# A change to a kernel

A Trainium2 kernel in raw Bass. Each change is traced through the code before it is run; then its result is given, and at the end why.

## The inputs

From the reference program:

~~~python
D_MODEL = 1024
BATCH = 1
SEQ = 256
DEPTH = 2
N_A = DEPTH // 2
N_B = DEPTH - N_A
GLA_HEADS = 4
GLA_QK = D_MODEL // 2
GLA_V = D_MODEL
GLA_HEAD_K = GLA_QK // GLA_HEADS
GLA_HEAD_V = GLA_V // GLA_HEADS
GATE_RANK = 16
GATE_TAU = 16.0
GLA_CHUNK = 64
GLA_IN = 2 * GLA_QK + 2 * GLA_V + GATE_RANK
SB_HEADS = 16
SB_HEAD_DIM = D_MODEL // SB_HEADS
BLOCK_Q = 128
D_FF = 4 * D_MODEL
DEEPNORM_ALPHA = (2.0 * DEPTH) ** 0.25
DEEPNORM_BETA = (8.0 * DEPTH) ** -0.25
LN_EPS = 1e-5
RMS_EPS = 1e-6
HEAD_DIM = 64
N_FOX_HEADS = D_MODEL // (2 * HEAD_DIM)
N_RET_HEADS = D_MODEL // (2 * HEAD_DIM)
FOX_WIDTH = N_FOX_HEADS * HEAD_DIM
RET_WIDTH = N_RET_HEADS * HEAD_DIM
MIX_WIDTH = FOX_WIDTH + RET_WIDTH
D_FF_2 = -(-8 * D_MODEL // (3 * 128)) * 128
CONV_WIDTH = 3
PLE_DIM = 256
Q_BLOCK = 128
RET_CHUNK = 128
ROPE_BASE = 10000.0
NORM_EPS = 1e-6
GN_EPS = 1e-5
IN_SIZES = (FOX_WIDTH, FOX_WIDTH, FOX_WIDTH, N_FOX_HEADS, RET_WIDTH, RET_WIDTH, RET_WIDTH, RET_WIDTH)
def setup_inputs(seed=0):
    out = dict(first_inputs(seed))
    for name, value in second_inputs(seed + 1).items():
        if name != "x":
            out[name + "_2"] = value
    return out
def setup_inputs(seed=0):
    import zlib
    import numpy as np
    out = dict(_drawn_inputs(seed))
    spreads = {}
    factors = {'gla_b_a': 4.48,
     'gla_norm_g': 8.0,
     'forget_bias_2': 25.52,
     'conv_b_2': 8.0,
     'ple_norm_w_2': 5.037}
    for name, (base, spread) in spreads.items():
        noise = np.random.default_rng([zlib.crc32(name.encode()), seed]).standard_normal(out[name].shape)
        drawn = base * np.exp(spread * noise) if base else spread * noise
        out[name] = __import__('jax').numpy.asarray(drawn.astype(out[name].dtype))
    for name, factor in factors.items():
        out[name] = (out[name] * factor).astype(out[name].dtype)
    return out
~~~

## The kernel

This version passes the check below. Parts that the changes do not touch are left out, as marked.

~~~python
import concourse.bass as bass
from concourse import mybir
from contextlib import ExitStack
import numpy as np
S = 256
D = 1024
NT = D // 128
FF = 4096
FF2 = 2816
DEPTH = 2
CW = 2048
N_UP = FF // 256
# ... lines 13 to 15 left out
LN_EPS, RMS_EPS = 1e-5, 1e-6
GN_EPS = LN_EPS
GLA_H, SB_H, FOX_H, RET_H = 4, 16, 8, 8
# ... lines 19 to 35 left out
FREE = dict(gla_in=0, mlp0=12, sb_in=12 + N_UP, mlp1=24 + N_UP, in0=24 + 2 * N_UP, in1=38 + 2 * N_UP)
# ... lines 37 to 41 left out
CONST = dict(ident=0, ones=128, blk=384, tri=512, neg=640, perm=768, scan=896, mask=1152, cos=1536, sin=1792, eps=2048, fold=2050)
NCONST = 2058
def build_program(nc, xT, xtok, lnp, wstream, wa1, wa2, wf, fbias, pT, params, consts, decay, out):
# ... lines 45 to 47 left out
    with ctx:
        def sb(name, shape, dt=f32):
            return ctx.enter_context(nc.sbuf_tensor(name, shape, dt))
        def sem(name):
            return ctx.enter_context(nc.semaphore(name))
        raw = sb("raw", [128, RAW, CW])
        whi = sb("whi", [128, SPLIT, CW], f32r)
        wlo = sb("wlo", [128, SPLIT, CW], f32r)
        hT = sb("hT", [128, NT, S])
        xs = sb("xs", [128, NT, 2, S], f32r)
        xhi, xlo = xs[:, :, 0, :], xs[:, :, 1, :]
        y = sb("y", [128, NT, S])
        sq = sb("sq", [128, NT, S])
        qT = sb("qT", [128, NT, S])
        kT = sb("kT", [128, NT, S])
        v = sb("v", [128, 2, D])
        gT = sb("gT", [128, NT, S])
        hhi = sb("hhi", [128, 3, 2, S], f32r)
        hlo = sb("hlo", [128, 3, 2, S], f32r)
        misc = sb("misc", [128, 3072])
        cst = sb("cst", [128, NCONST])
        pv = sb("pv", [128, NPV])
        wf_sb = sb("wf_sb", [128, DEPTH, NT, 32])
        wa1_sb = wf_sb[:, 0, :, :]
        fb_sb = sb("fb_sb", [FOX_H, DEPTH])
        low_rank = sb("low_rank", [128, 3, S])
# ... lines 74 to 79 stand in the diff
        def const(name, n):
            return cst[:, CONST[name]:CONST[name] + n]
        def par(name, i):
            return pv[:, PV[name] + i:PV[name] + i + 1]
        ident, blk, tri, neg, perm = (const(n, 128) for n in ("ident", "blk", "tri", "neg", "perm"))
        ones = const("ones", 128)
        fold = const("fold", FOX_H)
        cosT, sinT, scanm, maskadd = const("cos", S), const("sin", S), const("scan", S), const("mask", 384)
        eps_col = {LN_EPS: const("eps", 1), RMS_EPS: const("eps", 2)[:, 1:2]}
        def flat(t):
            return t[:, :, :].rearrange("p t s -> p (t s)")
        yf, sqf, qf, kf, gf, hf = (flat(t) for t in (y, sq, qT, kT, gT, hT))
        wa2_sb = sqf[:, 1536:2048]
        rs = misc[:, 2048:3072]
        rs1 = misc[:, 2048:2304]
        dec = misc[:, 0:2048].rearrange("p (h s) -> p h s", h=RET_H)
        def wide(ap, n):
            return ap.unsqueeze(1).to_broadcast([ap.shape[0], n, ap.shape[1]])
        def pair(t, j):
            return t[:, 2 * j:2 * j + 2, :]
        def two(ap):
            return ap.rearrange("p (t s) -> p t s", t=2)
        acc = ctx.enter_context(nc.psum_tensor("acc", [128, NT, S], f32))
# ... lines 103 to 105 left out
        def acc_bank(i):
            return acc[:, 2 * i:2 * i + 2, :].rearrange("p t s -> p (t s)")
        def in_bank(j):
            return j if j < 4 else j % 2
        raw_in = [sem(f"raw_in{i}") for i in range(RAW)]
        hi_made, lo_made = sem("hi_made"), sem("lo_made")
        chunk_used = sem("chunk_used")
        gemm_free = sem("gemm_free")
        const_in, wa1_in, par_in, dec_in, p_in = (sem(n) for n in ("const_in", "wa1_in", "par_in", "dec_in", "p_in"))
        x_in = [sem(f"x_in{q}") for q in range(4)]
        piece_in = [sem(f"piece_in{q}") for q in range(3)] + [raw_in[0]]
        piece_hi, piece_lo = sem("piece_hi"), sem("piece_lo")
        out_made, out_in = sem("out_made"), sem("out_in")
        acc_zero, acc_done, out_done = sem("acc_zero"), sem("acc_done"), sem("out_done")
        xh_made, x_made, h_made = sem("xh_made"), sem("x_made"), sem("h_made")
        y_made, mean_done, yc_made = sem("y_made"), sem("mean_done"), sem("yc_made")
        sq_made, var_done, rs_made = (sem(n) for n in ("sq_made", "var_done", "rs_made"))
        hid_cross, hid_sq, hid_hi, hid_lo = (sem(n) for n in ("hid_cross", "hid_sq", "hid_hi", "hid_lo"))
        a_cross, a_sum, g_cross, g_sum = (sem(n) for n in ("a_cross", "a_sum", "g_cross", "g_sum"))
        a_copied, conv_step, conv_made, gelu_made = (sem(n) for n in ("a_copied", "conv_step", "conv_made", "gelu_made"))
        prod_made, prod_hi, prod_lo = sem("prod_made"), sem("prod_hi"), sem("prod_lo")
        p_hi, p_lo, sig_made = sem("p_hi"), sem("p_lo"), sem("sig_made")
        wf_made, r_col_done, r_col_copied = sem("wf_made"), sem("r_col_done"), sem("r_col_copied")
        silu_made, sq_summed = sem("silu_made"), sem("sq_summed")
        z_scaled, gelu_scaled = sem("z_scaled"), sem("gelu_scaled")
        pick_made = sem("pick_made")
        proj_done = sem("proj_done")
        xt_in, gb_in = sem("xt_in"), sem("gb_in")
        ln_acc, ln_mean, ln_rs, ln_h, ln_T, ln_w = (sem("ln_" + n) for n in ("acc", "mean", "rs", "h", "T", "w"))
        dve_own, act_own, pool_own = sem("dve_own"), sem("act_own"), sem("pool_own")
        (a1_done, a1_copied, gate_done, g_ln, g_cum, g_exp, g_kend, g_dec, g_attd, g_attc, g_attm, g_ktd, g_ktc,
         g_ud, g_st, g_od, g_sq, g_var, g_rs) = (sem("gla_" + n) for n in (
             "a1_done", "a1_copied", "gate_done", "ln", "cum", "exp", "kend", "dec", "attd", "attc", "attm",
             "ktd", "ktc", "ud", "st", "od", "sq", "var", "rs"))
        s_z, s_abs, s_ln, s_sp, s_L, s_lw, s_w, s_wm, s_o = (sem("sb_" + n) for n in ("z", "abs", "ln", "sp", "L", "lw", "w", "wm", "o"))
        wf_in = sem("wf_in")
# ... lines 142 to 149 stand in the diff
            return acc_bank(2 * t + half) if n % 2 else bank(2 * t + half)
        def turn_bank(n, t, half):
            return bank(2 * t + half) if n % 2 else acc_bank(2 * t + half)
        def four(ap):
            return ap.rearrange("p (f s) -> p f s", f=4)
        def h_weighted(t, half):
            return four(kf[:, tok(t, half)])
        def x_part(x, t, half):
            return x[:, 4 * half:4 * half + 4, t * 128:t * 128 + 128]
        def piece(q):
            return slice(q * 512, q * 512 + 512)
        def sb_bank(h):
            return acc_bank(2 + h % 2) if h // 2 % 3 == 0 else bank((h - 2) % 6)
        class Own:
            def __init__(self, eng, s):
                self.eng, self.s, self.n = eng, s, 0
            def mark(self, ins):
                self.n += 1
                ins.then_inc(self.s, 1)
# ... lines 169 to 171 left out
            def sync(self, ins):
                self.need(self.mark(ins))
# ... lines 174 to 196 left out
        def split_hi(act, c, m=0, per=RAW):
# ... lines 198 to 202 left out
            act.copy(whi[:, c % SPLIT, :], raw[:, c % RAW, :]).then_inc(hi_made, 1)
# ... lines 204 to 212 left out
        def _(pe):
# ... lines 214 to 217 left out
            def gemm(c, b, x_need=None, tokens_out=False, m=0, turned=False):
# ... lines 219 to 221 left out
                if x_need is not None:
                    for k in range(NT):
                        if turned and k % 4 == 0:
                            pe.wait_ge(x_made, 4 * x_need + k // 2 + 2)
                        if not turned and k % 2 == 0:
                            pe.wait_ge(x_made, 4 * x_need + k // 2 + 1)
# ... lines 228 to 242 left out
            def first_gemm():
                for q in range(4):
                    pe.wait_ge(*((piece_lo, q + 1) if q < 3 else (lo_made, 1)))
                    pe.wait_ge(x_made, q + 1)
# ... lines 247 to 252 left out
            def wide_gemm(c, b, x_need=None, mc=0, between=None):
# ... lines 254 to 257 left out
                for k, t in order:
                    if x_need is not None and k % 2 == 0 and t == 0:
                        pe.wait_ge(x_made, 4 * x_need + k // 2 + 1)
# ... lines 261 to 268 left out
            def rows_gemm_half(c, X, t):
# ... lines 270 to 273 left out
                for k in range(NT):
                    if k % 4 == 0:
                        pe.wait_ge(x_made, 4 * X + 2 * t + k // 4 + 1)
# ... lines 277 to 281 left out
            def wide_half(c, X, t):
# ... lines 283 to 286 left out
                for k in range(NT):
                    if k % 4 == 0:
                        pe.wait_ge(x_made, 4 * X + 2 * t + k // 4 + 1)
# ... lines 290 to 335 left out
            def rows_product(n, c0, X, before_second, order, early):
                def x_of(j):
                    return xhi[:, 2 * j:2 * j + 2, :], xlo[:, 2 * j:2 * j + 2, :]
                for j in range(2):
                    pe.wait_ge(lo_made, c0 + j + 1)
                    pe.wait_ge(x_made, 4 * X + j + 1)
# ... lines 342 to 348 left out
                pe.wait_ge(x_made, 4 * X + 3)
# ... lines 350 to 352 left out
                pe.wait_ge(x_made, 4 * X + 4)
# ... lines 354 to 371 left out
            def squares_sum(n, o):
                pe.wait_ge(sq_summed, n + 1)
                pe.matmul(o, ones, sq[:, 0, :], start=True, stop=True).then_inc(var_done, 1)
# ... lines 375 to 385 left out
            def product_by_rows(c0, X, before_high, after_first):
                for j in range(4):
                    c = c0 + j
                    pe.wait_ge(lo_made, c + 1)
                    pe.wait_ge(x_made, 4 * X + j + 1)
# ... lines 391 to 404 left out
            def wide_product(c, n, free, x_need, tokens, between, second_half=False, wait_last=True):
                for j in range(n):
                    if j >= 4:
                        pe.wait_ge(gemm_free, free + j - 3)
# ... lines 409 to 416 left out
                if wait_last:
                    pe.wait_ge(gemm_free, free + n)
            def mlp(n, x_need, last_src, early):
# ... lines 420 to 422 left out
                def step(i, m=0):
                    cu = c0 + 2 * i - 1
                    if i > 1:
                        pe.wait_ge(gemm_free, m * 6 + (free + i - 1))
# ... lines 427 to 523 left out
            def first_updates():
                pe.wait_ge(gemm_free, FREE["gla_in"] + 8)
# ... lines 526 to 537 left out
            def output(h):
                for e in range(2):
                    ec = h * 256 + e * 128
                    for t in range(2):
                        pe.matmul(acc[:, 2 * h + e, t * 128:t * 128 + 128], v[:, t, ec:ec + 128],
                                  attm[:, t, h * 128:h * 128 + 128], start=True, stop=False, skip_group_check=True)
                        for n in (2 * t, 2 * t + 1):
                            if n:
                                sc = (n - 1) * 1024 + ec
                                mm = pe.matmul(acc[:, 2 * h + e, n * 64:n * 64 + 64], misc[:, sc:sc + 128],
# ... lines 548 to 563 left out
            wide_product(C_GLA_IN, 12, FREE["gla_in"], 0, range(4, 8),
                         {0: gate_input, 2: gate_logits, 7: turned_keys, 8: first_updates, 9: last_update,
                          10: first_outputs}, wait_last=False)
            pe.wait_ge(gemm_free, FREE["gla_in"] + 11)
            variance(0)
            pe.wait_ge(gemm_free, FREE["gla_in"] + 12)
# ... lines 570 to 576 left out
            def sb_scores(p):
                if p >= 3:
                    pe.wait_ge(s_w, 2 * p - 4)
                else:
                    pe.wait_ge(gemm_free, FREE["sb_in"] + (9, 10, 12)[p])
# ... lines 582 to 584 left out
            def sb_sums(h):
                b, L = sb_bank(h), yf[:, (h % 4) * 384:(h % 4) * 384 + 384]
# ... lines 587 to 590 left out
            def sb_values(p):
                if p >= 4:
                    pe.wait_ge(x_made, 4 * 4 + p // 2 - 1)
                pe.wait_ge(s_wm, 2 * p + 2)
                W0, W1 = (sqf[:, (h % 4) * 384:(h % 4) * 384 + 384] for h in (2 * p, 2 * p + 1))
# ... lines 596 to 600 left out
            wide_product(C_SB_IN, 12, FREE["sb_in"], 3, range(4), {9: lambda: sb_scores(0), 10: sb_second}, True, wait_last=False)
# ... lines 602 to 617 left out
            mlp(1, 5, yf, None)
            for L in range(DEPTH):
                X = 6 + 4 * L
# ... lines 621 to 625 left out
                def forget_fold():
                    pe.wait_ge(f_copied, L + 1)
                    pe.matmul(acc[0:FOX_H, 1, :], fold, a1_sb, start=True, stop=True,
                              skip_group_check=True).then_inc(f_log, 1)
                def scale_column():
                    pe.wait_ge(rs_made, 3 * L + 1)
                    for t in range(2):
                        mm = pe.matmul(acc[:, 4, t:t + 1], rs1[:, t * 128:t * 128 + 128], ident[:, 0:1],
                                       start=(t == 0), stop=True, skip_group_check=True)
                    mm.then_inc(r_col_done, 1)
                def rotate(n):
                    pe.wait_ge(gemm_free, FREE[f"in{L}"] + 8 + 2 * n)
                    if n == 0:
                        pe.wait_ge(r_col_copied, L + 1)
                    else:
                        pe.wait_ge(r_rdy, 2 * L + 1)
                    for t in range(4, NT):
                        mm = pe.matmul(acc[:, t, :], perm, (kT if n else qT)[:, t, :], start=(t % 2 == 0),
                                       stop=True, skip_group_check=True)
                    mm.then_inc(r_rot, 1)
                def fox_scores(p):
                    done = FOX_H * L
                    if p == 0:
                        pe.wait_ge(f_cum, L + 1)
                        pe.wait_ge(gemm_free, FREE[f"in{L}"] + 4)
# ... lines 651 to 668 left out
                def fox_turn(p):
                    for h in (2 * p, 2 * p + 1):
                        b, P = bank(2 + h % 2), sqf[:, (h % 2) * 384:(h % 2) * 384 + 384]
# ... lines 672 to 675 left out
                def fox_values(p):
                    if p == 0:
                        pe.wait_ge(gemm_free, FREE[f"in{L}"] + 6)
                    pe.wait_ge(f_tc, FOX_H * L + 2 * p + 2)
                    value_pair(p, p * 128, sqf[:, 768:1152], sqf[:, 1152:1536]).then_inc(f_o, 2)
                for j in range(14):
                    if j >= 4:
                        pe.wait_ge(gemm_free, FREE[f"in{L}"] + (j - 3 if j < 6 else j - 1))
                    gemm(C_IN[L] + j, in_bank(j), X if j == 0 else None, j in (4, 5, 10, 11), turned=L == 0)
                    if j == 0:
                        forget_logits()
                    if j == 1:
                        forget_fold()
                        squares_sum(3 * L, acc[:, 7, :])
# ... lines 690 to 693 left out
                    if 4 <= j < 12:
                        (fox_turn if j % 2 else fox_scores)((j - 4) // 2)
                    if j in (8, 10):
                        rotate((j - 8) // 2)
                for i in range(RET_H // 2 + 1):
                    if i < RET_H // 2:
                        if i == 0:
                            pe.wait_ge(f_tc, FOX_H * (L + 1))
                            pe.wait_ge(r_rdy, 2 * L + 2)
                        if i == 1:
                            pe.wait_ge(gemm_free, FREE[f"in{L}"] + 14)
                        if i >= 2:
                            pe.wait_ge(r_m, RET_H * L + 2 * i - 2)
                        m0, m1 = score_pair(bank((2 + 2 * i) % 4), bank((3 + 2 * i) % 4), 4 + i, kT, qT)
                        m0.then_inc(r_s, 1)
                        m1.then_inc(r_s, 1)
# ... lines 710 to 725 stand in the diff
                for j in range(4):
                    if j == 3:
                        pe.wait_ge(rs_made, 3 * L + 3)
                    gemm(C_GATE[L] + j, j, X + 3 if j == 0 else None)
                    if j == 1:
                        squares_sum(3 * L + 2, bank(3)[:, 0:S])
                ple_projection(C_PROJ[L], L)
            sums(sq, sq_made, 4 * 6, bank(0)[:, 0:S], var_done)
        @block.scalar
        def _(act):
            own = Own(act, act_own)
            act.dma_start(wa1_sb[:, :, :], wa1).then_inc(wa1_in, 16)
            def x_high(X, src, waits):
                for j in range(4):
                    act.wait_ge(*waits(j))
                    act.copy(pair(xhi, j), src(j)).then_inc(xh_made, 1)
            def from_h(X):
                return lambda j: (h_made, H_OF[X] + j + 1)
            def squares(n, src, made, base):
                for j in range(4):
                    act.wait_ge(made, base + j + 1)
                    act.activation(pair(sq, j), pair(src, j), ACT.Square).then_inc(sq_made, 1)
            def power(r, psum, scale, eps):
                own.sync(act.activation(r, psum, ACT.Ln, bias=eps_col[eps], scale=scale))
                return act.activation(r, r, ACT.Exp, scale=-0.5)
            def inverse_root(n, psum, eps):
                act.wait_ge(var_done, n + 1)
                power(rs1, psum, 1 / D, eps).then_inc(rs_made, 1)
            def layer_norm(n, X, last=False):
                def scale(t):
                    act.wait_ge(ln_mean, 2 * n + t + 1)
                    st = ln_st[:, t, :]
                    own.sync(act.activation(gf[:, 0:1024], yf[:, t * D:t * D + D], ACT.Square, bias=st[:, 2:3],
# ... lines 759 to 761 left out
                def high(t, half):
                    act.wait_ge(ln_w if last else ln_T, (0 if last else 4 * n) + 2 * t + half + 1)
                    b = h_weighted(t, half) if last else four(turn_bank(n, t, half))
                    act.copy(x_part(xhi, t, half), b).then_inc(xh_made, 1)
                def keep(t, half):
                    act.wait_ge(ln_T, 4 * n + 2 * t + half + 1)
                    return act.copy(x_part(hT, t, half), four(turn_bank(n, t, half)))
# ... lines 769 to 781 left out
            def load_gb(n):
                act.dma_start(sqf, lnp[n]).then_inc(gb_in, 16)
            def weighted_high(n, w, i0, j):
                act.wait_ge(y_made, 4 * n + j + 1)
                for t in (2 * j, 2 * j + 1):
                    ins = act.activation(xhi[:, t, :], hT[:, t, :], ACT.Copy, scale=par(w, i0 + t))
                ins.then_inc(xh_made, 1)
            def squares_of_h(n):
                squares(n, hT, y_made, 4 * n)
            def evacuate(c, n, dest, between):
                for j in range(n):
# ... lines 793 to 795 left out
                    if func is None:
                        act.copy(d, two(bank(j % 4))).then_inc(gemm_free, 1)
                    else:
                        act.activation(d, two(bank(j % 4)), func, scale=scale).then_inc(gemm_free, 1)
# ... lines 800 to 806 left out
            def mlp(n):
                c0, free, h0 = C_MLP[n], FREE[f"mlp{n}"], N_UP * n
                def crossed(c, i, m=0):
                    act.wait_ge(chunk_used, m * 12 + (c + 1))
                    act.copy(pair(qT, i % 3), cross_half(2 * (i % 2))).then_inc(hid_cross, 1)
                def high(i, m=0):
                    s = i % 3
                    act.wait_ge(hid_sq, m * 6 + (h0 + i + 1))
                    act.copy(hhi[:, s, :, :], pair(qT, s)).then_inc(hid_hi, 1)
# ... lines 816 to 830 left out
            def ffn(L):
# ... lines 832 to 837 left out
                def a_crossed(c, i, m=0):
                    act.wait_ge(chunk_used, m * RAW + (c + 1))
                    act.copy(two(yf[:, 0:512]), cross_half(0)).then_inc(a_cross, 1)
                def g_crossed(c, i, m=0):
                    act.wait_ge(chunk_used, m * RAW + (c + 1))
                    act.copy(two(yf[:, 512:1024]), cross_half(2)).then_inc(g_cross, 1)
                def high(i, m=0):
                    s = i % 2
                    act.wait_ge(prod_made, m * 2 + (b + i + 1))
                    act.copy(hhi[:, s, :, :], two(gf[:, s * 512:s * 512 + 512])).then_inc(prod_hi, 1)
                split_hi(act, c0 + AHEAD)
                inverse_root(3 * L + 1, acc[:, 7, :], RMS_EPS)
# ... lines 850 to 868 left out
            for q in range(4):
                act.wait_ge(x_in[q], 16)
                act.copy(pair(xhi, q), pair(hT, q)).then_inc(xh_made, 1)
                act.wait_ge(piece_in[q], 16)
                act.copy(whi[:, 0, piece(q)], raw[:, 0, piece(q)]).then_inc(piece_hi if q < 3 else hi_made, 1)
# ... lines 874 to 877 left out
            def a1_copy():
                act.wait_ge(a1_done, 1)
                act.copy(a1_sb, acc[:, 0, :]).then_inc(a1_copied, 1)
                act.wait_ge(x_made, 4)
                act.dma_start(hf, xtok).then_inc(xt_in, 16)
                act.dma_start(wf_sb[:, :, :, :], wf).then_inc(wf_in, 16)
            def gate_ln():
                act.wait_ge(gate_done, 1)
                act.wait_ge(par_in, 3 * 16)
                for h in range(GLA_H):
                    n = own.mark(act.activation(sqf[:, h * 256:h * 256 + 256], acc[:, 2 + h, :], ACT.Abs,
                                                bias=par("b_a", h)))
                own.need(n)
                own.sync(act.activation(sqf[:, 0:1024], sqf[:, 0:1024], ACT.Exp, scale=-1.0))
                act.activation(sqf[:, 0:1024], sqf[:, 0:1024], ACT.Ln, bias=1.0).then_inc(g_ln, 1)
            def gate_exp():
                act.wait_ge(g_cum, 2)
                act.activation(yf[:, 0:1024], yf[:, 0:1024], ACT.Exp, scale=1 / 16).then_inc(g_exp, 1)
                act.activation(sqf[:, 0:1024], yf[:, 1024:2048], ACT.Exp, scale=1 / 16).then_inc(g_exp, 1)
                act.activation(sqf[:, 1024:2048], yf[:, 1024:2048], ACT.Exp, scale=-1 / 16).then_inc(g_exp, 1)
# ... lines 898 to 903 left out
            def keys_copied():
                act.wait_ge(g_ktd, 1)
                own.mark(act.copy(yf[:, 0:512], acc_bank(0)))
                act.copy(yf[:, 512:1024], acc_bank(1)).then_inc(g_ktc, 1)
                for t in range(2):
                    act.wait_ge(g_attd, t + 1)
                    act.copy(sqf[:, 1024 + t * 512:1536 + t * 512], acc_bank(2 + t)).then_inc(g_attc, 1)
            def squares_of_o(h):
                act.wait_ge(g_od, h + 1)
                act.activation(pair(kT, h), pair(acc, h), ACT.Square).then_inc(g_sq, 1)
            def inverse_root_of_o(h):
                act.wait_ge(g_var, h + 1)
                power(rs[:, h * 256:h * 256 + 256], bank(2 + h % 2)[:, 0:256], 1 / 256, RMS_EPS).then_inc(g_rs, 1)
            def high_of_o(h):
                act.wait_ge(h_made, H_OF[1] + h + 1)
                act.copy(pair(xhi, h), pair(y, h)).then_inc(xh_made, 1)
# ... lines 920 to 957 left out
            def sb_weights(h):
# ... lines 959 to 961 left out
                act.activation(sqf[:, (h % 4) * 384:(h % 4) * 384 + 384], sb_bank(h)[:, 0:384],
                               ACT.Exp).then_inc(s_w, 1)
            def sb_out_high(j):
                act.wait_ge(s_o, 4 * j + 4)
                act.copy(pair(xhi, j), pair(acc, j % 2)).then_inc(xh_made, 1)
# ... lines 967 to 992 left out
            for L in range(DEPTH):
                X = 6 + 4 * L
# ... lines 995 to 1000 left out
                inverse_root(3 * L, acc[:, 7, :], RMS_EPS)
# ... lines 1002 to 1006 left out
                def p_high():
                    act.wait_ge(p_in, 16 * (L + 1))
                    act.copy(hhi[:, 2, :, :], two(gf[:, 1024:1536])).then_inc(p_hi, 1)
# ... lines 1010 to 1012 left out
                act.copy(r_col[:, :], acc[:, 4, 0:2]).then_inc(r_col_copied, 1)
                for j in (3, 4):
                    split_hi(act, C_IN[L] + j + AHEAD)
                def v_evacuate(j, part):
                    act.wait_ge(chunk_used, C_IN[L] + j + 1)
                    act.wait_ge(gemm_free, FREE[f"in{L}"] + j)
# ... lines 1019 to 1021 left out
                    act.activation(dest[:, 1, :], b[:, 256:512], ACT.Copy, scale=r_col[:, 1:2]).then_inc(gemm_free, 1)
                for j in range(4, 14):
# ... lines 1024 to 1027 left out
                    if i < FOX_H and i % 2 == 0:
                        for h in (i, i + 1):
                            P, st = sqf[:, (h % 2) * 384:(h % 2) * 384 + 384], stat[:, h % 4, :]
# ... lines 1031 to 1033 left out
                                           accum_out=st[:, 5:6]).then_inc(f_e, 1)
                    elif i < FOX_H:
                        for h in (i - 1, i):
                            act.wait_ge(f_td, FOX_H * L + h + 1)
                            if h >= 2:
                                act.wait_ge(f_o, FOX_H * L + 2 * (h // 2))
                            act.copy(sqf[:, 768 + (h % 2) * 384:1152 + (h % 2) * 384],
                                     bank(2 + h % 2)[:, 0:384]).then_inc(f_tc, 1)
                    if j == 9:
                        p_high()
                    if j >= 12:
                        act.wait_ge(gemm_free, FREE[f"in{L}"] + j + 1)
                        act.activation(pair(gT, j - 12), pair(gT, j - 12), ACT.Silu).then_inc(silu_made, 1)
                load_exp_ln()
                act.wait_ge(chunk_used, C_IN[L] + 14)
                for j in range(2):
                    act.wait_ge(f_o, FOX_H * L + 4 * j + 4)
# ... lines 1051 to 1063 stand in the diff
                    act.copy(pair(xhi, 2 + j), pair(y, 2 + j)).then_inc(xh_made, 1)
                for j in (2, 3):
                    split_hi(act, C_OUT[L] + j + AHEAD)
                for j in range(4):
                    weighted_high(3 * L + 1, "ffn_w", 8 * L, j)
                squares_of_h(3 * L + 1)
                ffn(L)
                load_exp_ln()
                for j in range(4):
                    weighted_high(3 * L + 2, "ple_w", 8 * L, j)
                split_hi(act, C_GATE[L] + AHEAD)
                squares_of_h(3 * L + 2)
                split_hi(act, C_GATE[L] + 1 + AHEAD)
                inverse_root(3 * L + 2, bank(3)[:, 0:S], RMS_EPS)
                for j in range(4):
                    if 1 <= j < 3:
# ... lines 1080 to 1092 left out
        def _(dve):
            own = Own(dve, dve_own)
            def x_low(X, src, js=range(4)):
                for j in js:
                    dve.wait_ge(xh_made, 4 * X + j + 1)
                    dve.tensor_tensor(pair(xlo, j), src(j), pair(xhi, j).bitcast(f32), ALU.subtract).then_inc(x_made, 1)
# ... lines 1099 to 1101 left out
            def zero_acc(s, n):
                dve.wait_ge(s, n)
                dve.memset(acc[:, :, :], 0.0).then_inc(acc_zero, 1)
            def layer_norm(n, X, last=False):
                dest = yf if last else hf
                def residual(t, half):
# ... lines 1108 to 1111 left out
                    return own.mark(dve.scalar_tensor_tensor(yf[:, tok(t, half)], hf[:, tok(t, half)], ALPHA,
                                                             ln_bank(n, t, half), ALU.mult, ALU.add,
                                                             accum_out=ln_st[:, t, half:half + 1]))
                def centre(t):
                    st = ln_st[:, t, :]
                    dve.tensor_scalar(st[:, 2:3], st[:, 0:1], st[:, 1:2], -1 / D, ALU.add, ALU.mult).then_inc(ln_mean, 1)
                    dve.wait_ge(ln_mean, 2 * n + t + 1)
                    return [own.mark(dve.scalar_tensor_tensor(hf[:, tok(t, half)], yf[:, tok(t, half)], st[:, 2:3],
                                                              sqf[:, half * 512:half * 512 + 512], ALU.add, ALU.mult))
                            for half in range(2)]
                def normed(t, half, centred):
# ... lines 1123 to 1125 left out
                    dve.scalar_tensor_tensor(dest[:, tok(t, half)], hf[:, tok(t, half)], ln_st[:, t, 4:5],
                                             sqf[:, D + half * 512:D + half * 512 + 512], ALU.mult,
                                             ALU.add).then_inc(ln_h, 1)
                def weighted(t, half):
                    w = pv[:, PV["attn_w"] + 4 * half:PV["attn_w"] + 4 * half + 4]
                    dve.wait_ge(ln_T, 4 * n + 2 * t + half + 1)
                    dve.tensor_tensor(h_weighted(t, half), four(turn_bank(n, t, half)),
                                      w.unsqueeze(2).to_broadcast([128, 4, 128]), ALU.mult).then_inc(ln_w, 1)
                def low(t, halves=range(2)):
                    for half in halves:
                        dve.wait_ge(xh_made, 4 * X + 2 * t + half + 1)
                        dve.tensor_tensor(x_part(xlo, t, half),
                                          h_weighted(t, half) if last else four(turn_bank(n, t, half)),
                                          x_part(xhi, t, half).bitcast(f32), ALU.subtract).then_inc(x_made, 1)
# ... lines 1140 to 1166 left out
            def weighted_low(X, w, i0, js=range(4)):
                for j in js:
                    dve.wait_ge(xh_made, 4 * X + j + 1)
                    for t in (2 * j, 2 * j + 1):
                        ins = dve.scalar_tensor_tensor(xlo[:, t, :], hT[:, t, :], par(w, i0 + t),
                                                       xhi[:, t, :].bitcast(f32), ALU.mult, ALU.subtract)
                    ins.then_inc(x_made, 1)
            def sum_squares(n):
                dve.wait_ge(sq_made, 4 * n + 4)
                own.sync(dve.tensor_tensor(sq[:, 0:4, :], sq[:, 0:4, :], sq[:, 4:8, :], ALU.add))
                own.sync(dve.tensor_tensor(sq[:, 0:2, :], sq[:, 0:2, :], sq[:, 2:4, :], ALU.add))
                dve.tensor_tensor(sq[:, 0, :], sq[:, 0, :], sq[:, 1, :], ALU.add).then_inc(sq_summed, 1)
            def final_norm():
                dve.wait_ge(rs_made, 6 + 1)
                for j in range(4):
                    for t in (2 * j, 2 * j + 1):
                        ins = dve.scalar_tensor_tensor(y[:, t, :], hT[:, t, :], par("fin_w", t), rs1, ALU.mult, ALU.mult)
                    ins.then_inc(out_made, 1)
            def mlp(n):
                c0, free, h0 = C_MLP[n], FREE[f"mlp{n}"], N_UP * n
                def hidden(i, m=0):
                    s = i % 3
                    dve.wait_ge(hid_cross, m * 6 + (h0 + i + 1))
                    dve.tensor_tensor(pair(kT, s), main_half(2 * (i % 2)), pair(qT, s), ALU.add).then_inc(gemm_free, 1)
                    dve.wait_ge(gemm_free, m * 6 + (free + i + 1))
                    dve.scalar_tensor_tensor(pair(qT, s), pair(kT, s), 0.0, pair(kT, s), ALU.max,
                                             ALU.mult).then_inc(hid_sq, 1)
# ... lines 1194 to 1220 left out
            def ffn(L):
# ... lines 1222 to 1224 left out
                def a_part(c, i, m=0):
                    s = i % 2
                    at, half = yf[:, 1024:1536], yf[:, 0:512]
                    dve.wait_ge(a_cross, m * 2 + (b + i + 1))
                    dve.tensor_tensor(two(at), main_half(0), two(half), ALU.add).then_inc(a_sum, 1)
                    dve.wait_ge(a_sum, m * 2 + (b + i + 1))
                    pad = qf[:, s * 516:s * 516 + 516].rearrange("p (t s) -> p t s", t=2)
                    dve.tensor_tensor(pad[:, :, 2:258], two(at), wide(rs1, 2), ALU.mult).then_inc(a_copied, 1)
                def conv(i, m=0):
                    s = i % 2
                    dve.wait_ge(a_copied, m * 2 + (b + i + 1))
                    for step in range(3):
                        for t in range(2):
# ... lines 1238 to 1241 left out
                            if step == 0:
                                bias = pv[:, bass.ds(tile + (PV["conv_b"] + L * FT), 1)]
                                ins = dve.tensor_scalar(o, qf[:, at:at + 256], w, bias, ALU.mult, ALU.add)
                            else:
                                ins = dve.scalar_tensor_tensor(o, qf[:, at:at + 256], w, o, ALU.mult, ALU.add)
                        ins.then_inc(conv_step if step < 2 else conv_made, 1)
                        if step < 2:
                            dve.wait_ge(conv_step, m * 4 + (2 * (b + i) + step + 1))
                def g_total(i, m=0):
                    dve.wait_ge(g_cross, m * 2 + (b + i + 1))
                    dve.tensor_tensor(two(yf[:, 1536:2048]), main_half(2), two(yf[:, 512:1024]), ALU.add).then_inc(g_sum, 1)
                def gated(c, i, m=0):
# ... lines 1254 to 1256 left out
                    dve.tensor_tensor(a, a, wide(rs1, 2), ALU.mult).then_inc(gelu_scaled, 1)
# ... lines 1258 to 1261 left out
                    dve.tensor_tensor(gf[:, s * 512:s * 512 + 512], kf[:, 1024 + s * 512:1536 + s * 512],
                                      yf[:, 1536:2048], ALU.mult).then_inc(prod_made, 1)
# ... lines 1264 to 1305 left out
            for h in range(GLA_H):
                s = slice(h * 256, h * 256 + 256)
                last = dve.tensor_tensor_scan(b4[:, s], scanm, yf[:, s], 0.0, ALU.mult, ALU.add)
# ... lines 1309 to 1311 left out
            dve.tensor_tensor(yf[:, 0:1024].rearrange("p (a c) -> p a c", c=64), b3[:, :, 63:64].to_broadcast([128, 16, 64]),
# ... lines 1313 to 1315 left out
            dve.wait_ge(gemm_free, 4)
            dve.wait_ge(g_exp, 1)
            for h in range(GLA_H):
                dve.tensor_tensor(kT[:, 4 + h, :], kT[:, h, :], y[:, h, :], ALU.mult).then_inc(g_kend, 1)
# ... lines 1320 to 1322 left out
            own.mark(dve.scalar_tensor_tensor(qf[:, 0:1024], qf[:, 0:1024], GLA_SCALE, sqf[:, 0:1024], ALU.mult, ALU.mult))
            dve.tensor_tensor(kf[:, 0:1024], kf[:, 0:1024], sqf[:, 1024:2048], ALU.mult).then_inc(g_dec, 1)
            dve.wait_ge(wf_in, 16)
            for L in range(DEPTH):
                w = pv[:, PV["attn_w"] + 8 * L:PV["attn_w"] + 8 * L + 8].unsqueeze(2).to_broadcast([128, NT, 32])
                ins = dve.tensor_tensor(wf_sb[:, L, :, :], wf_sb[:, L, :, :], w, ALU.mult)
            ins.then_inc(wf_made, 1)
            split_lo(dve, 7 + AHEAD)
            split_lo(dve, 8 + AHEAD)
            for n in range(3):
                dve.wait_ge(g_ud, max(n + 1, 2))
                for h in range(GLA_H):
                    u = acc_bank(2 * (n % 2) + h // 2)[:, (h % 2) * 256:(h % 2) * 256 + 256]
                    at = n * 1024 + h * 256
                    if n == 0:
                        ins = dve.tensor_copy(misc[:, at:at + 256], u)
                    else:
                        d = sqf[:, h * 256 + n * 64 + 63:h * 256 + n * 64 + 64]
                        ins = dve.scalar_tensor_tensor(misc[:, at:at + 256], misc[:, at - 1024:at - 768], d, u,
                                                       ALU.mult, ALU.add)
                ins.then_inc(g_st, 1)
# ... lines 1344 to 1348 left out
            for h in range(GLA_H):
                dve.wait_ge(g_rs, h + 1)
                own.sync(dve.tensor_tensor(pair(y, h), pair(acc, h), wide(rs[:, h * 256:h * 256 + 256], 2), ALU.mult))
                for e in range(2):
                    t = 2 * h + e
                    ins = dve.scalar_tensor_tensor(y[:, t, :], y[:, t, :], par("gla_g", e), gT[:, t, :],
                                                   ALU.mult, ALU.mult)
                ins.then_inc(h_made, 1)
# ... lines 1357 to 1363 left out
            dve.wait_ge(x_made, 8)
# ... lines 1365 to 1377 left out
            def sb_softplus(h):
# ... lines 1379 to 1382 left out
                dve.scalar_tensor_tensor(yf[:, s:s + 384], sb_bank(h)[:, 0:384], 0.0, a, ALU.max, ALU.add).then_inc(s_sp, 1)
            def sb_out_low(j):
                x_low(4, lambda i: pair(acc, i % 2), [j])
# ... lines 1386 to 1420 left out
            def add_to_h(j, psum):
                dve.tensor_tensor(pair(hT, j), pair(hT, j), psum, ALU.add).then_inc(y_made, 1)
            for L in range(DEPTH):
                X = 6 + 4 * L
# ... lines 1425 to 1427 left out
                dve.tensor_copy(a1_sb, acc[:, 0, :]).then_inc(f_copied, 1)
# ... lines 1429 to 1431 left out
                dve.tensor_tensor(cum[:, 1, :], acc[0:FOX_H, 1, :], rs1[0:FOX_H, :], ALU.mult).then_inc(f_logit, 1)
                def scaled(j, dest, scale=1.0):
                    dve.wait_ge(chunk_used, C_IN[L] + j + 1)
                    if j in (6, 12):
                        dve.wait_ge(gemm_free, FREE[f"in{L}"] + j)
                    dve.scalar_tensor_tensor(dest, two(bank(in_bank(j))), scale, wide(rs1, 2), ALU.mult,
                                             ALU.mult).then_inc(gemm_free, 1)
                scaled(0, pair(qT, 0), 0.125)
                dve.wait_ge(f_ln, L + 1)
                own.sync(dve.tensor_scalar(cum[:, 1, :], cum[:, 1, :], fb_sb[:, L:L + 1], 0.0, ALU.add, ALU.min))
                own.sync(dve.tensor_tensor(cum[:, 1, :], cum[:, 1, :], cum[:, 0, :], ALU.subtract))
                own.sync(dve.tensor_tensor_scan(cum[:, 2, :], cst[0:FOX_H, CONST["ones"]:CONST["ones"] + S], cum[:, 1, :],
                                                0.0, ALU.mult, ALU.add))
                dve.wait_ge(pick_made, L + 1)
                for a in (0, 64):
                    n = own.mark(dve.tensor_scalar(cum_hl[a:a + FOX_H, :], cum[:, 2, :], -1.0, None, ALU.mult))
                own.need(n)
                for a in (0, 64):
                    ins = dve.scalar_tensor_tensor(cum_hl[a + 32:a + 32 + FOX_H, :], cum[:, 2, :], -1.0,
                                                   cum_hl[0:FOX_H, :].bitcast(f32), ALU.mult, ALU.subtract)
                ins.then_inc(f_cum, 1)
# ... lines 1453 to 1457 left out
                def rotary(n):
                    t, turned = (kT if n else qT)[:, 4:8, :], gT[:, 0:4, :]
                    dve.wait_ge(r_rot, 2 * L + n + 1)
                    own.mark(dve.tensor_tensor(t, t, wide(cosT, 4), ALU.mult))
                    own.sync(dve.tensor_tensor(turned, acc[:, 4:8, :], wide(sinT, 4), ALU.mult))
                    dve.tensor_tensor(t, t, turned, ALU.add).then_inc(r_rdy, 1)
                for j in range(4, 14):
# ... lines 1465 to 1468 left out
                    elif j >= 12:
                        dve.wait_ge(r_rdy, 2 * L + 2)
                        scaled(j, pair(gT, j - 12))
                    if j < 12 and j % 2 == 0:
                        for h in (j - 4, j - 3):
                            b, st, P = bank(2 + h % 2), stat[:, h % 4, :], sqf[:, (h % 2) * 384:(h % 2) * 384 + 384]
# ... lines 1475 to 1477 left out
                            own.mark(dve.tensor_tensor_reduce(P[:, 0:128], b[:, 0:128], maskadd[:, 0:128], 1.0, -3.0e38,
                                                              ALU.add, ALU.max, st[:, 0:1]))
                            own.sync(dve.tensor_tensor_reduce(P[:, 128:384], b[:, 128:384], maskadd[:, 128:384], 1.0,
                                                              -3.0e38, ALU.add, ALU.max, st[:, 1:2]))
                            dve.tensor_scalar(st[:, 2:4], st[:, 0:2], -1.0, None, ALU.mult).then_inc(f_mx, 1)
                    if j < 13:
                        split_lo(dve, C_IN[L] + j + 1 + AHEAD)
                    if j < 12 and j % 2 == 0:
                        for h in (j - 4, j - 3):
                            st, P = stat[:, h % 4, :], sqf[:, (h % 2) * 384:(h % 2) * 384 + 384]
                            dve.wait_ge(f_e, FOX_H * L + h + 1)
                            own.sync(dve.reciprocal(st[:, 6:8], st[:, 4:6]))
                            dve.tensor_scalar(P[:, 0:128], P[:, 0:128], st[:, 6:7], None, ALU.mult)
                            dve.tensor_scalar(P[:, 128:384], P[:, 128:384], st[:, 7:8], None, ALU.mult).then_inc(f_p, 1)
                    if j in (8, 10):
                        rotary((j - 8) // 2)
                    if j == 9:
# ... lines 1495 to 1500 stand in the diff
                    dve.wait_ge(r_s, RET_H * L + h + 1)
                    if h >= 4:
                        dve.wait_ge(r_o, RET_H * L + 2 * (h // 2) - 2)
                    dve.tensor_tensor(sqf[:, s:s + 256], b[:, 0:256], dec[:, h, :], ALU.mult)
                    dve.tensor_tensor(sqf[:, s + 256:s + 384], b[:, 256:384], dec[:, h, 0:128],
                                      ALU.mult).then_inc(r_m, 1)
# ... lines 1507 to 1522 stand in the diff
                split_lo(dve, C_OUT[L] + 1 + AHEAD)
                split_lo(dve, C_OUT[L] + 2 + AHEAD)
                for j in range(4):
                    rows_ready(L, C_OUT[L], j)
                    add_to_h(j, two(bank(j)))
                    if j:
                        weighted_low(X + 2, "ffn_w", 8 * L, [j - 1])
                weighted_low(X + 2, "ffn_w", 8 * L, [3])
                split_lo(dve, C_OUT[L] + 3 + AHEAD)
                sum_squares(3 * L + 1)
                ffn(L)
                for j in range(4):
                    acc_ready(ZERO[f"ffn{L}"], C_FFN[L] + 3 * N_FF - 1, j)
                    add_to_h(j, pair(acc, j))
                    if j:
                        weighted_low(X + 3, "ple_w", 8 * L, [j - 1])
                weighted_low(X + 3, "ple_w", 8 * L, [3])
                split_lo(dve, C_GATE[L] + AHEAD)
                sum_squares(3 * L + 2)
                for j in range(4):
# ... lines 1543 to 1547 left out
                    dve.tensor_tensor(pair(kT, j), two(bank(j)), wide(rs1, 2), ALU.mult).then_inc(z_scaled, 1)
                for j in range(4):
                    dve.wait_ge(*((proj_done, 3 * L + j + 1) if j < 3 else (chunk_used, C_PROJ[L] + 1)))
                    dve.wait_ge(sig_made, 4 * L + j + 1)
                    own.sync(dve.tensor_tensor(pair(kT, j), pair(kT, j), pair(acc, j), ALU.mult))
                    add_to_h(j, pair(kT, j))
                    if j and L + 1 < DEPTH:
                        weighted_low(X + 4, "attn_w", 8 * L + 8, [j - 1])
                if L + 1 < DEPTH:
                    weighted_low(X + 4, "attn_w", 8 * L + 8, [3])
# ... lines 1558 to 1560 left out
        def _(pool):
            own = Own(pool, pool_own)
            for t in range(2):
                pool.wait_ge(g_attc, t + 1)
                a = sqf[:, 1024 + t * 512:1536 + t * 512]
# ... lines 1566 to 1574 left out
            for h in range(SB_H + 2):
                if h >= 2:
                    g = h - 2
                    pool.wait_ge(s_w, g + 1)
                    strict(sqf[:, (g % 4) * 384:(g % 4) * 384 + 384]).then_inc(s_wm, 1)
                if h < SB_H:
                    pool.wait_ge(s_sp, h + 1)
                    strict(yf[:, (h % 4) * 384:(h % 4) * 384 + 384]).then_inc(s_L, 1)
            for L in range(DEPTH):
# ... lines 1584 to 1586 left out
                for a in (0, 32, 64, 96):
                    r = slice(a, a + FOX_H)
                    ins = pool.tensor_copy(pick[r, :, :], ident[r, r].unsqueeze(2).to_broadcast([FOX_H, FOX_H, 128]))
                    if a == 96:
                        ins.then_inc(pick_made, 1)
# ... lines 1592 to 1636 left out
def _constants():
# ... lines 1638 to 1645 left out
    parts = dict(ident=p == f, ones=np.ones((128, 256)), blk=p // 64 == f // 64, tri=-(p >= f).astype(float),
# ... lines 1647 to 1651 left out
def _decays():
    gamma = 1.0 - np.exp2(-5.0 - np.arange(RET_H))
    i, j = np.arange(S)[None, None, :], np.arange(128)[:, None, None]
    lg = np.log1p(-np.exp2(-5.0 - np.arange(RET_H)))[None, :, None]
    t = np.where(i >= j, np.exp(lg * np.maximum(i - j, 0)), 0.0)
    return t.reshape(128, RET_H * S).astype(np.float32)
# ... lines 1658 to 1681 left out
~~~

## The check

Each version is built for the chip and then run in the instruction-level simulator with its race detector on. The run must end, and the outputs must be finite and agree with the reference within bounds. A version can fail by a data race, a semaphore race, a deadlock, NaN or inf, wrong values, a read of memory that it has not written, or a refusal by the build. The simulator fills memory that was never written with NaN and refuses most reads of bytes that still belong to an earlier tile.

## Change 1, to the kernel above

~~~diff
--- before.py
+++ after.py
@@ -74,6 +74,7 @@
         a1_sb, cum = low_rank[:, 0, :], low_rank[0:FOX_H, :, :]
         r_col = sb("r_col", [128, 2])
         ln_st = sb("ln_st", [128, 2, 5])
+        v_sum = sb("v_sum", [128, 2, RET_H])
         stat = sb("stat", [128, 4, 8])
         pick = hhi[0:104, 0:2, :, :].rearrange("p a b (c m) -> p (a b c) m", m=128)
         cum_hl = hlo[0:104, 0, 0, :]
@@ -142,8 +143,8 @@
         f_part, f_copied = sem("fox_part"), sem("fox_copied")
         f_log, f_logit, f_ln, f_cum, f_z, f_mx, f_e, f_p, f_td, f_tc, f_o = (
             sem("fox_" + n) for n in ("log", "logit", "lnf", "cum", "z", "mx", "e", "p", "td", "tc", "o"))
-        r_rot, r_rdy, r_s, r_m, r_o, r_c, r_mean, r_yc, r_sq, r_var, r_rs = (
-            sem("ret_" + n) for n in ("rot", "rdy", "s", "m", "o", "c", "mean", "yc", "sq", "var", "rs"))
+        r_rot, r_rdy, r_s, r_m, r_o, r_vs, r_vc, r_sq, r_var, r_rs = (
+            sem("ret_" + n) for n in ("rot", "rdy", "s", "m", "o", "vs", "vc", "sq", "var", "rs"))
         def tok(t, half):
             return slice(t * D + half * 512, t * D + half * 512 + 512)
         def ln_bank(n, t, half):
@@ -710,16 +711,15 @@
                     if i >= 1:
                         h = 2 * i - 2
                         pe.wait_ge(r_m, RET_H * L + h + 2)
+                        if i == 1:
+                            pe.wait_ge(r_vc, L + 1)
                         W0, W1 = (sqf[:, (g % 4) * 384:(g % 4) * 384 + 384] for g in (h, h + 1))
                         value_pair(4 + i - 1, 512 + h * 64, W0, W1).then_inc(r_o, 2)
-                for j in range(2):
-                    pe.wait_ge(r_c, 2 * L + j + 1)
-                    pe.matmul(acc_bank(2 + j), blk, yf[:, 1024 + j * 512:1536 + j * 512], start=True,
-                              stop=True).then_inc(r_mean, 1)
                 def variances():
                     for e in range(2):
                         pe.wait_ge(r_sq, 2 * L + e + 1)
-                        pe.matmul(acc_bank(2 + e), blk, sqf[:, e * 512:e * 512 + 512], start=True,
+                        pe.wait_ge(x_made, 4 * (X + 1) + e + 1)
+                        pe.matmul(acc_bank(e), blk, sqf[:, e * 512:e * 512 + 512], start=True,
                                   stop=True).then_inc(r_var, 1)
                 product_by_rows(C_OUT[L], X + 1, None, variances)
                 ffn(L, X + 2)
@@ -1051,13 +1051,10 @@
                     act.copy(pair(xhi, j), pair(acc, j)).then_inc(xh_made, 1)
                 for j in range(2):
                     act.wait_ge(r_o, RET_H * L + 4 * j + 4)
-                    act.copy(pair(y, 2 + j), pair(acc, 2 + j)).then_inc(r_c, 1)
-                for j in range(2):
-                    act.wait_ge(r_yc, 2 * L + j + 1)
-                    act.activation(pair(sq, j), pair(y, 2 + j), ACT.Square).then_inc(r_sq, 1)
+                    act.activation(pair(sq, j), pair(acc, 2 + j), ACT.Square).then_inc(r_sq, 1)
                 for j in range(2):
                     act.wait_ge(r_var, 2 * L + j + 1)
-                    power(rs[:, j * 512:j * 512 + 512], acc_bank(2 + j), 1 / 64, GN_EPS).then_inc(r_rs, 1)
+                    power(rs[:, j * 512:j * 512 + 512], acc_bank(j), 1 / 64, GN_EPS).then_inc(r_rs, 1)
                 split_hi(act, C_OUT[L] + 1 + AHEAD)
                 for j in range(2):
                     act.wait_ge(h_made, H_OF[X + 1] + j + 1)
@@ -1495,6 +1492,14 @@
                         dve.wait_ge(p_hi, L + 1)
                         dve.tensor_tensor(hlo[:, 2, :, :], two(gf[:, 1024:1536]), hhi[:, 2, :, :].bitcast(f32),
                                           ALU.subtract).then_inc(p_lo, 1)
+                dve.wait_ge(gemm_free, FREE[f"in{L}"] + 12)
+                by_head = v[:, :, 512:1024].rearrange("p t (h d) -> p t h d", d=64)
+                dve.tensor_reduce(v_sum[:, :, :], by_head, mybir.AxisListType.X, ALU.add).then_inc(r_vs, 1)
+                dve.wait_ge(r_vs, L + 1)
+                for t in range(2):
+                    ins = dve.scalar_tensor_tensor(by_head[:, t], v_sum[:, t, :].unsqueeze(2).to_broadcast([128, RET_H, 64]),
+                                                   -1 / 64, by_head[:, t], ALU.mult, ALU.add)
+                ins.then_inc(r_vc, 1)
                 dve.wait_ge(dec_in, 16)
                 for h in range(RET_H):
                     s, b = (h % 4) * 384, bank((2 + h) % 4)
@@ -1507,16 +1512,11 @@
                     if h == 5:
                         x_low(X + 1, lambda j: pair(acc, j), [0])
                 x_low(X + 1, lambda j: pair(acc, j), [1])
-                for j in range(2):
-                    dve.wait_ge(r_mean, 2 * L + j + 1)
-                    dve.scalar_tensor_tensor(pair(y, 2 + j), pair(acc, 2 + j), -1 / 64, pair(y, 2 + j), ALU.mult,
-                                             ALU.add).then_inc(r_yc, 1)
                 split_lo(dve, C_OUT[L] + AHEAD)
-                dve.wait_ge(r_yc, 2 * L + 2)
                 for j in range(2):
                     r, t = rs[:, j * 512:j * 512 + 512], yf[:, 1024 + j * 512:1536 + j * 512]
                     dve.wait_ge(r_rs, 2 * L + j + 1)
-                    own.sync(dve.tensor_tensor(t, t, r, ALU.mult))
+                    own.sync(dve.tensor_tensor(t, acc_bank(2 + j), r, ALU.mult))
                     dve.wait_ge(silu_made, 2 * L + j + 1)
                     dve.tensor_tensor(t, t, gf[:, j * 512:j * 512 + 512], ALU.mult).then_inc(h_made, 1)
                     x_low(X + 1, lambda i: pair(y, i), [2 + j])
~~~

### Trace

1. The hunks, in order.
   - Allocation: new SBUF `v_sum` [128, 2, 8]. Growth is 64 bytes per partition, so no space sum is needed.
   - Semaphores: `r_c`, `r_mean`, `r_yc` go; `r_vs`, `r_vc` come.
   - PE: a wait on `r_vc` at i == 1; two mean matmuls go; the variances move from `acc_bank(2 + e)` to `acc_bank(e)` behind an `x_made` wait.
   - ACT: the copy into `y` goes; Square reads `pair(acc, 2 + j)` directly and writes `pair(sq, j)` after only `r_o`; `power` reads `acc_bank(j)`.
   - DVE, before the decays: `v[:, :, 512:1024]` is summed per head and centred in place.
   - DVE, tail: the centring of `y` goes, with the `r_mean` and `r_yc` waits; the first multiply reads `acc_bank(2 + j)`.

2. Algebra. Is centring v the same as centring the output? The output of a head is a weighted sum over tokens of v, with the same weight for all 64 columns, so the mean over d of the output is the weighted sum of the token means. `value_pair(4 + i - 1, 512 + h * 64, ...)` takes columns 512 to 1023, 64 per head, matching `(h d)` with d=64. The stt gives sum * (-1/64) + v. The values agree up to rounding.

3. Is v complete when DVE reduces it? The wait is `gemm_free >= FREE + 12`. Products 0 to 11 give the first twelve increments, those of j = 10 and 11 by ACT among them, and DVE's `scaled(12)` already waited for `FREE + 12` before adding its own. So ACT's writes of columns 512:1024 have landed. Fox values read columns 0 to 511 only, so the in-place write touches none of their bytes.

4. `v_sum`: written by the reduce with `r_vs`, and the next DVE instruction waits `r_vs >= L + 1` (1, then 2) before reading. The Trainium skill says that a same-engine read-after-write on VectorE needs a semaphore, and this one is present. The in-place stt has three-dimensional operands [128, 8, 64] in SBUF, one broadcast with step 0, and an immediate scalar, so nothing illegal appears. `r_vc` is on the second stt. PE waits `r_vc >= L + 1` at i == 1, ahead of its first retention value read. DVE issues this before the `r_m` increments that PE also needs, and it waits only for products already drained, so no cycle arises.

5. Variance banks. `acc_bank(0)` and `acc_bank(1)` hold the fox outputs, tiles 0 to 3. Their readers are ACT's `pair(xhi, j)` copy and DVE's `x_low` [0] and [1]. `pe.wait_ge(x_made, 4 * (X + 1) + e + 1)` requires the DVE subtraction of pair e, which itself waited for `xh_made` of the ACT copy. Both readers of the bank are done before the overwrite. Those two `x_made` increments do not depend on the variances, so PE gets past the wait.

6. Tail read. DVE reads `acc_bank(2 + j)` after `r_rs >= 2L + j + 1`, which follows `r_var`, `r_sq` and `r_o >= 8L + 4j + 4`. The tensor_tensor has one PSUM input, which is allowed. Its destination t is `pair(y, 2 + j)`, and `own.sync` covers the second multiply.

7. Removed waits on the ACT side. Previously Square for j=0 waited for `r_yc`, which needed `r_mean`. PE issued the mean matmul after the whole i loop, and DVE made `r_yc` after all eight decay products. Square was therefore behind every use of the retention weights. Now the only wait is `act.wait_ge(r_o, RET_H * L + 4 * j + 4)`. The question is whether `sq[:, 0:2, :]` is free at that point.

8. Bytes. `sqf` is the flat view of `sq`. Square j=0 writes `pair(sq, 0)`, columns 0 to 511. DVE writes decayed weights at s = (h % 4) * 384:
   - heads 0 to 3: columns 0:384, 384:768, 768:1152, 1152:1536;
   - heads 4 and 5: columns 0:384 and 384:768 again.
   PE reads W0, W1 from the same slots.

9. Run for L=0.
   - PE i=1: heads 0, 1 into tile 4, `r_o` = 2.
   - i=2: heads 2, 3 into tile 5, `r_o` = 4.
   - i=3: waits `r_m >= 6`, reads heads 4, 5 from columns 0:768, `r_o` = 6.
   - i=4: heads 6, 7, `r_o` = 8.
   DVE writes head 4 after `r_s >= 5` and `r_o >= 2`, head 5 after `r_s >= 6` and `r_o >= 2`. ACT Square j=0 starts at `r_o >= 4` and writes columns 0:512.
   After i=2 is done, ACT may square into 0:512 while DVE is still writing heads 4 and 5 there, or after it and before PE's i=3 read. DVE waits on `r_s` and `r_o`, never on `r_sq`, in this loop; PE's i=3 wait is on `r_m`.

10. Does an earlier ACT wait hold Square back? The nearest printed ones before it are `chunk_used >= C_IN[L] + 14` and `f_o >= 8L + 4j + 4`, both for products finished earlier, and the fox copies into `xhi`. None depends on heads 4 to 7. ACT is in order, but its predecessors give no edge to PE's i=3 matmuls or to DVE's writes of heads 4 and 5. The conflict is unclosed: write against write with DVE in columns 0:512, and write against read with PE.

11. Square j=1 waits for `r_o >= 8`, when all eight heads are read, and writes columns 512:1024. That one is safe. In PSUM, Square j=0 reads acc bank 2 (tiles 4, 5) while PE writes tiles 6 and 7 in bank 3, so no bank is shared.

12. Weighing. The centring, the moved variance bank and the new semaphores hold on the printed lines. The fault is the early Square of the first retention pair over the slots of heads 4 and 5, in both layers. It is missing order on every schedule, so the race detector should meet it, ahead of any comparison of values; heads 4 and 5 could also come out wrong where the timing falls badly. No stall or unwritten read precedes it. The forecast is a data race on `sq`.

Verdict before the run: it fails with a data race (chance of passing: 3 in 100).

### Result

The version failed with a data race.

~~~text
RaceCondition: Single-core race (core 0)
WRITE(sq) without proper synchronization with prior op READ(sq) which is PE instruction #4244, but this WRITE is only synchronized with PE instructions through #4239.
Prior Instruction I-4128 :  PE Matmult wait:S[ret_m]>=6 out=[dt.float32@acc_set+1536:[[2048, 64], [1, 256]]] in=[dt.float32@sq_set:[[2048, 128], [1, 256]], dt.float32@v_set+768:[[2048, 128], [1, 64]]] start_tensor_calc=True stop_tensor_calc=False tile_size=(128, 64) tile_position=(0, 0) 
Current Instruction I-7602 : ACT Activation wait:S[ret_o]>=4 out=[dt.float32@sq_set:[[2048, 128], [1, 512]]] in=[dt.float32@acc_set+1024:[[2048, 128], [1, 512]], 0, 1, 0] func=ActivationFunctionType.Square  update:S[ret_sq]++1
~~~

## Trying a fix

Step 9 found this fault. The prior matmul, with `ret_m` >= 6 and `v_set+768`, reads head 4's weights; the current ACT Square, behind `ret_o` >= 4, overwrites `sq` columns 0:512. Square must wait until every retention value product has finished: `r_o` at `RET_H * (L + 1)`.

~~~diff
--- before.py
+++ after.py
@@ -1051,5 +1051,5 @@
                     act.copy(pair(xhi, j), pair(acc, j)).then_inc(xh_made, 1)
                 for j in range(2):
-                    act.wait_ge(r_o, RET_H * L + 4 * j + 4)
+                    act.wait_ge(r_o, RET_H * (L + 1))
                     act.activation(pair(sq, j), pair(acc, 2 + j), ACT.Square).then_inc(r_sq, 1)
                 for j in range(2):
~~~

Counts 8 and 16 are reached only after PE has read all eight weight slots, and each PE read waited for DVE's `r_m`, so both conflicts close. No cycle appears: the retention loops never wait for `r_sq`, and the fox copies precede the Squares. Counts and space are unchanged. The remaining risk is a second fault that the first one hid in the moved variance banks, the in-place centring, or left-out lines of `product_by_rows`; the printed waits order all of these. Chance of passing: 88 in 100.

The patched version passed the check.

The pass confirms the order in the simulator; the patched version was not run on a chip. The patch cures the fault but adds more order than needed. "Square must wait until every retention value product has finished" is too strong: for j = 0, `RET_H * L + 6` covers heads 4 and 5. It also orders that Square after the value products of heads 6 and 7, which read none of its columns. "All eight weight slots" are eight heads in four slots. The printed waits cannot show the order of the left-out lines of `product_by_rows`; for those the try rests on the pass.

## Why change 1 failed

The code and the message turn on one rule: a write that reuses scratch must be ordered after every earlier read and write of those bytes.

The original Square had the same target but waited for `r_yc`. That followed `r_mean`, from a matmul issued after PE's whole loop, and DVE made it after its eight decay products.

A chip would be exposed as well, since the Trainium skill's architecture page says that engines run in parallel and are synchronised only by semaphores; the failing version was not run there.

The trace in hindsight. The forecast was right. Steps 7 to 10 decided it and hold. Step 3's account of ACT's drain for j = 10 and 11 and of the fox columns, and the value reads in steps 2 and 9, lean on `v_evacuate` and `value_pair` bodies that are partly or wholly left out; the message supports the value columns for head 4.

The patched version's pass supports steps 3 to 6 in the simulator: the centring of `v`, the `x_made` guard on the variance banks and the PSUM multiply remain there unchanged. The DVE half of the conflict in step 10 stays unnamed by the message; it rests on the printed waits. Step 1's small growth does not by itself make a space sum needless, since `RAW` and `SPLIT` are left out; that the version was built and run settles the space.

To carry over. When a change removes a stage between a producer and a scratch write, list every reader and writer of the scratch bytes that the removed waits had ordered, and check that the order that remains still covers each of them, rotating slots included.
